# A change to a kernel

A Trainium2 kernel in Tile. Each change is traced through the code before it is run; then its result is given, and at the end why.

## The inputs

From the reference program:

~~~python
D_MODEL = 4096
BATCH = 1
SEQ = 256
DEPTH = 1
MIX_WIDTH = D_MODEL
CONV_WIDTH_CH = MIX_WIDTH // 2
ATTN_HEADS = 16
HEAD_DIM = 128
ATTN_WIDTH = ATTN_HEADS * HEAD_DIM
CONV_KERNEL = 31
DILATED_PATTERNS = ((128, 1), (512, 4), (2048, 16))
ATTN_BLOCK = 128
REL_BUCKETS = 32
REL_MAX_DISTANCE = 1024
NORM_EPS = 1e-6
LN_EPS = 1e-5
NEG_INF = -1e30
IN_SPLITS = (CONV_WIDTH_CH, CONV_WIDTH_CH, CONV_WIDTH_CH,
             ATTN_WIDTH, ATTN_WIDTH, ATTN_WIDTH, ATTN_WIDTH)
IN_WIDTH = sum(IN_SPLITS)
kernel_name = "hybrid_conformer_conv_dilated_window_attn_encoder"
_drawn_inputs = setup_inputs
def setup_inputs(seed: int = 0) -> dict:
    key = jax.random.key(seed)
    ks = jax.random.split(key, 12)
    f32 = jnp.float32
    x = jax.random.normal(ks[0], (BATCH, SEQ, D_MODEL), f32)
    norm_g = 1.0 + 0.02 * jax.random.normal(ks[1], (DEPTH, D_MODEL), f32)
    w_in = jax.random.normal(ks[2], (DEPTH, D_MODEL, IN_WIDTH), f32) * D_MODEL ** -0.5
    q_norm_g = 1.0 + 0.02 * jax.random.normal(ks[3], (DEPTH, HEAD_DIM), f32)
    k_norm_g = 1.0 + 0.02 * jax.random.normal(ks[4], (DEPTH, HEAD_DIM), f32)
    rel_bias = 0.5 * jax.random.normal(ks[5], (REL_BUCKETS, ATTN_HEADS), f32)
    conv_w = jax.random.normal(ks[6], (DEPTH, CONV_KERNEL, CONV_WIDTH_CH), f32) * CONV_KERNEL ** -0.5
    conv_b = 0.02 * jax.random.normal(ks[7], (DEPTH, CONV_WIDTH_CH), f32)
    conv_ln_g = 1.0 + 0.02 * jax.random.normal(ks[8], (DEPTH, CONV_WIDTH_CH), f32)
    conv_ln_b = 0.02 * jax.random.normal(ks[9], (DEPTH, CONV_WIDTH_CH), f32)
    w_out = jax.random.normal(ks[10], (DEPTH, MIX_WIDTH, D_MODEL), f32) * MIX_WIDTH ** -0.5
    return {"x": x, "norm_g": norm_g, "w_in": w_in, "q_norm_g": q_norm_g, "k_norm_g": k_norm_g,
            "rel_bias": rel_bias, "conv_w": conv_w, "conv_b": conv_b, "conv_ln_g": conv_ln_g,
            "conv_ln_b": conv_ln_b, "w_out": w_out}
def setup_inputs(seed=0):
    import zlib
    import numpy as np
    out = dict(_drawn_inputs(seed))
    spreads = {}
    factors = {'norm_g': 7.086,
     'q_norm_g': 8.0,
     'k_norm_g': 8.0,
     'conv_b': 5.978,
     'conv_ln_g': 8.0,
     'conv_ln_b': 8.0}
    for name, (base, spread) in spreads.items():
        noise = np.random.default_rng([zlib.crc32(name.encode()), seed]).standard_normal(out[name].shape)
        drawn = base * np.exp(spread * noise) if base else spread * noise
        out[name] = __import__('jax').numpy.asarray(drawn.astype(out[name].dtype))
    for name, factor in factors.items():
        out[name] = (out[name] * factor).astype(out[name].dtype)
    return out
~~~

## The kernel

This version passes the check below.

~~~python
import math
from collections import deque
from contextlib import ExitStack
import numpy as np
import concourse.bass as bass
import concourse.tile as tile
from concourse import mybir
from concourse._compat import with_exitstack
F32 = mybir.dt.float32
F32R = mybir.dt.float32r
AF = mybir.ActivationFunctionType
ALU = mybir.AluOpType
AX = mybir.AxisListType
P = 128
S = 256
D = 4096
KT = D // P
NH = 16
DH = 128
CW = 2048
TAPS = 31
MID = TAPS // 2
NORM_EPS = 1e-6
LN_EPS = 1e-5
SCALE = DH ** -0.5
NEG = -1e30
RB = 32
NDEL = 2 * S
DVE_STEP, ACT_STEP = 950, 1400
AHEAD = 3
RAW = 3
XN_LOAD = {1 + (5 * c + 1) // 2: c for c in range(8)}
XN_SQUARE = {n + 5 + s: (c, s) for n, c in XN_LOAD.items() for s in range(2)}
EVAC_TABLE = {"conv": AF.Sigmoid, "agv": AF.Silu, "gate": AF.Silu}
C_VAL, C_GLU, C_GATE, C_Q, C_K, C_V, C_AG = (2048 * i for i in range(7))
GROUPS = [("conv", cb, C_GLU + 512 * cb, C_VAL + 512 * cb) for cb in range(4)]
for _hg in range(4):
    GROUPS.append(("agv", _hg, C_AG + 512 * _hg, C_V + 512 * _hg))
    GROUPS.append(("qk", _hg, C_Q + 512 * _hg, C_K + 512 * _hg))
GROUPS += [("gate", gp, C_GATE + 1024 * gp, C_GATE + 1024 * gp + 512) for gp in range(2)]
N_IN = len(GROUPS)
GROUPS += [("out", og, 1024 * og, 1024 * og + 512) for og in range(4)]
VECS = {"conv_b": 0, "ln_g": 16, "ln_b": 32, "q_g": 48, "k_g": 49}
def _relative():
    bucket, pattern = np.zeros(NDEL, np.int64), np.zeros(NDEL, np.float32)
    half, exact, dmax = RB // 2, RB // 4, 1024
    for m in range(NDEL):
        d = m - (S - 1)
        n = abs(d)
        if n < exact:
            b = n
        else:
            b = exact + int(
                np.float32(np.log(np.float32(n) / np.float32(exact)))
                / np.float32(math.log(dmax / exact))
                * np.float32(half - exact)
            )
            b = min(b, half - 1)
        b += half if d > 0 else 0
        bucket[m] = b
        c = int(n <= 64) + int(n % 4 == 0 and n <= 256) + int(n % 16 == 0 and n <= 1024)
        pattern[m] = math.log(c) if c else NEG
    return bucket, pattern
class Lane:
    def __init__(self, width):
        self.gens = deque()
        self.width = width
    def add(self, gen):
        self.gens.append(gen)
    def step(self, left):
        spent = 0
        for gen in list(self.gens)[: self.width]:
            if min(left) <= 0:
                break
            try:
                cost = next(gen) or 0
            except StopIteration:
                self.gens.remove(gen)
                continue
            cost = cost if isinstance(cost, tuple) else (cost, 0)
            for i in range(2):
                left[i] -= cost[i]
            spent += sum(cost)
        return spent
@with_exitstack
def layer_kernel(
    ctx: ExitStack,
    tc: tile.TileContext,
    x,
    x_cols,
    w,
    vecs,
    conv_w,
    bias_rows,
    out,
):
    nc = tc.nc
    xs = x[0].rearrange("(s p) d -> p s d", p=P)
    const = ctx.enter_context(tc.tile_pool(name="const", bufs=1))
    sb = ctx.enter_context(tc.tile_pool(name="sb", bufs=1))
    ps = ctx.enter_context(tc.tile_pool(name="ps", bufs=1, space=bass.MemoryType.PSUM))
    def t4(name):
        return sb.tile([P, 4, 256], F32, tag="c4", bufs=15, name=name)
    def t2(name):
        return sb.tile([P, 512], F32, tag="t2", bufs=6, name=name)
    def h2(name):
        return t2(name).rearrange("p (a b) -> p a b", a=2)
    def side(name):
        return ps.tile([P, 512], F32, tag="side", bufs=4, name=name)
    ones = const.tile([P, P], F32, name="ones")
    nc.vector.memset(ones, 1.0 / CW)
    def rsqrt(src, shape, mul, eps, name):
        n = int(np.prod(shape[1:]))
        tag = "rs_small" if n <= 32 else "rs_big"
        v = sb.tile(shape, F32, tag=tag, bufs=6, name=name + "v")
        r = sb.tile(shape, F32, tag=tag, bufs=6, name=name + "r")
        t = sb.tile(shape, F32, tag=tag, bufs=6, name=name + "t")
        cost = 60 + n
        nc.vector.tensor_scalar(v, src, mul, eps, op0=ALU.mult, op1=ALU.add)
        yield cost
        nc.scalar.activation(r, v, AF.Sqrt)
        yield
        nc.vector.reciprocal(r, r)
        nc.vector.tensor_mul(t, r, r)
        yield 3 * cost
        nc.vector.tensor_mul(t, t, v)
        nc.vector.tensor_scalar(t, t, -0.5, 1.5, op0=ALU.mult, op1=ALU.add)
        nc.vector.tensor_mul(r, r, t)
        yield 3 * cost
        return r
    warm = const.tile([P, 1], F32, name="warm")
    first_x = const.tile([P, KT + S], F32, name="first_x")
    g_cols = first_x[:, 0:KT]
    vec_cols = const.tile([P, 50], F32, name="vec_cols")
    def col(nm, i=0):
        return vec_cols[:, VECS[nm] + i : VECS[nm] + i + 1]
    n_pairs = KT // 2
    groups, n_in = GROUPS, N_IN
    NG = len(groups)
    raw_tiles = {}
    def load_pair(j, cuts=(0, 2048), between=None):
        g, jj = divmod(j, n_pairs)
        if g >= NG:
            return
        if groups[g][0] == "out":
            jj = (jj + n_pairs // 2) % n_pairs
        rt = sb.tile([P, 2048], F32, tag="raw", bufs=RAW, name=f"raw{j}")
        raw_tiles[j] = rt.rearrange("p (k c) -> p k c", k=2)
        for lo, hi in zip(cuts, cuts[1:]):
            nc.sync.dma_start(rt[:, lo:hi], w[g, jj, :, lo:hi])
            if between and hi == 1024:
                between()
    w_split = {}
    def split_w(n):
        if n >= NG * KT:
            return
        j, kk = divmod(n, 2)
        src = raw_tiles[j][:, kk]
        wh = sb.tile([P, 1024], F32R, tag="wh", bufs=AHEAD + 1, name=f"wh{n}")
        wl = sb.tile([P, 1024], F32R, tag="wl", bufs=AHEAD + 1, name=f"wl{n}")
        if n:
            nc.scalar.copy(wh, src)
            nc.vector.tensor_sub(wl, src, wh.bitcast(F32))
        else:
            a, b = slice(0, 512), slice(512, 1024)
            nc.vector.tensor_copy(wh[:, a], src[:, a])
            split_x(0)
            nc.scalar.copy(wh[:, b], src[:, b])
            for c in (a, b):
                nc.vector.tensor_sub(wl[:, c], src[:, c], wh[:, c].bitcast(F32))
        w_split[n] = (wh, wl)
        if kk == 1:
            del raw_tiles[j]
            load_pair(j + RAW)
    xh, xl = {}, {}
    def new_split(k, nm):
        h = sb.tile([P, S], F32R, tag="xh", bufs=KT, name=f"{nm}h{k}")
        l = sb.tile([P, S], F32R, tag="xl", bufs=KT, name=f"{nm}l{k}")
        return h, l
    ss = const.tile([P, 2, 8], F32, name="ss")
    xT, x_chunks = {}, {}
    def load_xT(k0, n, queue):
        t = t4(f"xT{k0}")
        queue.dma_start(
            t[:, :n, :].rearrange("p a b -> p (a b)"),
            x_cols[:, KT + S * k0 : KT + S * (k0 + n)],
        )
        for i in range(n):
            xT[k0 + i] = t[:, i, :]
    def load_x(c):
        t = t4(f"x{c}").rearrange("p a b -> p (a b)").rearrange("p (s d) -> p s d", s=2)
        nc.sync.dma_start(t, xs[:, :, 512 * c : 512 * c + 512])
        x_chunks[c] = t
    def square_x(c, s):
        junk = t2(f"junk{c}_{s}")
        nc.scalar.activation(
            junk, x_chunks[c][:, s, :], AF.Square, accum_out=ss[:, s, c : c + 1]
        )
    def split_x(k):
        h, l = new_split(k, "x")
        src = xT.pop(k)
        nc.scalar.activation(h, src, AF.Copy, scale=g_cols[:, k : k + 1])
        nc.vector.scalar_tensor_tensor(
            l, src, g_cols[:, k : k + 1], h.bitcast(F32), op0=ALU.mult, op1=ALU.subtract
        )
        xh[k], xl[k] = h, l
    state = {}
    def finish_rstd():
        tot = const.tile([P, 2], F32, name="sstot")
        nc.vector.reduce_sum(tot, ss, axis=AX.X)
        r = yield from rsqrt(tot, [P, 2], 1.0 / D, NORM_EPS, "rx")
        keep = const.tile([P, 2], F32, name="rstd")
        nc.vector.tensor_copy(keep, r)
        state["rstd"] = [keep[:, s : s + 1] for s in range(2)]
    gqk = const.tile([P, 1], F32, name="gqk")
    wT = const.tile([P, 16, TAPS], F32, name="wT")
    bias_dram = tc.dram_tile([NH, NDEL], F32, name="bias_dram")
    def setup_gen():
        for _ in range(8):
            yield
        nc.sync.dma_start(vec_cols, vecs)
        nc.sync.dma_start(wT.rearrange("p a b -> p (a b)"), conv_w)
        for _ in range(4):
            yield
        nc.vector.tensor_mul(gqk, col("q_g"), col("k_g"))
        yield
        tb = t4("tb").rearrange("p a b -> p (a b)")[0:NH, :]
        nc.sync.dma_start(tb, bias_rows)
        for _ in range(4):
            yield
        nc.vector.tensor_add(tb[:, :NDEL], tb[:, :NDEL], tb[:, NDEL:])
        nc.sync.dma_start(bias_dram, tb[:, :NDEL])
        yield 600
    aT, cT, mixA = {}, {}, {}
    conv_ready = {}
    def backwards(ap):
        *lead, (step, n) = ap.ap
        return bass.AP(
            tensor=ap.tensor, offset=ap.offset + (n - 1) * step, ap=[*lead, [-step, n]]
        )
    def turn(tile_, name, flip=False):
        tmp = t4(name)
        src = tile_.rearrange("p a b -> p (a b)")
        flat = tmp.rearrange("p a b -> p (a b)")
        for s in range(2):
            nc.vector.transpose(flat[:, 512 * s : 512 * s + 512], src[:, 512 * s : 512 * s + 512])
            yield 620
        blocks = flat.rearrange("p (s t b x) -> p s t b x", s=2, t=4, b=4)
        dst = src.rearrange("p (t s a x) -> p s t a x", t=4, s=2, a=4)
        for b in range(4):
            for a in range(4):
                v = blocks[32 * a : 32 * a + 32, :, :, b, :]
                to = 3 - a if flip else a
                nc.scalar.copy(
                    dst[32 * b : 32 * b + 32, :, :, to, :], backwards(v) if flip else v
                )
                if a % 2 == 1:
                    yield 0, 620
    def glu_post(cb, a):
        yield
        yield from turn(a, f"turn_a{cb}")
        aT[cb] = a
        conv_ready[cb] = True
    def conv_gen(cb):
        while cb not in conv_ready:
            yield
        a = aT[cb]
        c = cT[cb] = t4(f"cT{cb}")
        for tp in range(0, 4, 2):
            for t in (tp, tp + 1):
                ch = 4 * cb + t
                nc.vector.tensor_scalar(
                    c[:, t, :], a[:, t, :], wT[:, ch, MID : MID + 1], col("conv_b", ch),
                    op0=ALU.mult, op1=ALU.add,
                )
                yield 335
            for k in range(TAPS):
                sh = k - MID
                if sh == 0:
                    continue
                lo, hi = max(0, -sh), min(S, S - sh)
                for t in (tp, tp + 1):
                    ch = 4 * cb + t
                    nc.vector.scalar_tensor_tensor(
                        c[:, t, lo:hi], a[:, t, lo + sh : hi + sh], wT[:, ch, k : k + 1],
                        c[:, t, lo:hi], op0=ALU.mult, op1=ALU.add,
                    )
                    yield 335
    def bcast4(ap):
        return bass.AP(tensor=ap.tensor, offset=ap.offset, ap=[ap.ap[0], [0, 4], [1, S]])
    def channel_mean(srcs, name):
        tot = sb.tile([P, S], F32, tag="rs_big", bufs=6, name=name + "tot")
        for i, make in enumerate(srcs):
            v = make()
            if i:
                part = sb.tile([P, S], F32, tag="rs_big", bufs=6, name=f"{name}p{i}")
            else:
                part = tot
            nc.vector.reduce_sum(part, v.rearrange("p t s -> p s t"), axis=AX.X)
            yield 1135
            if i:
                nc.vector.tensor_add(tot, tot, part)
                yield 335
        yield
        yield
        pm = side(name + "pm")
        nc.tensor.matmul(pm[:, :S], ones, tot, start=True, stop=True)
        yield
        return pm
    conv_done = {}
    def ln_gen():
        pm = yield from channel_mean([lambda cb=cb: cT[cb] for cb in range(4)], "mu")
        mu = sb.tile([P, S], F32, tag="rs_big", bufs=6, name="mu")
        nc.scalar.copy(mu, pm[:, :S])
        yield
        for cb in range(4):
            nc.vector.tensor_sub(cT[cb], cT[cb], bcast4(mu))
            yield 1135
        def square(cb):
            sq = t4(f"sq{cb}")
            nc.scalar.activation(sq, cT[cb], AF.Square)
            return sq
        pv = yield from channel_mean([lambda cb=cb: square(cb) for cb in range(4)], "va")
        r = yield from rsqrt(pv[:, :S], [P, S], 1.0, LN_EPS, "rc")
        for cb in range(4):
            nc.vector.tensor_mul(cT[cb], cT[cb], bcast4(r))
            yield 1135
        for cb in range(4):
            for t in range(4):
                ch = 4 * cb + t
                nc.scalar.activation(
                    cT[cb][:, t, :], cT[cb][:, t, :], AF.Silu,
                    bias=col("ln_b", ch), scale=col("ln_g", ch),
                )
                if t % 2 == 1:
                    yield 900
            conv_done[cb] = True
    mix_ready = {}
    def gate_post(cb, g):
        yield
        yield from turn(g, f"turn_g{cb}")
        while cb not in conv_done:
            yield
        for t in range(4):
            nc.vector.tensor_mul(cT[cb][:, t, :], cT[cb][:, t, :], g[:, t, :])
            mix_ready[NH + 4 * cb + t] = cT[cb][:, t, :]
            yield 335
    def ag_post(hg, ag):
        yield
        yield from turn(ag, f"turn_ag{hg}")
        mixA[hg] = ag
    vt, qt, kt = {}, {}, {}
    qk_ready = {}
    def qk_norm(hg):
        st = sb.tile([P, 16], F32, tag="rs_small", bufs=6, name=f"ssqk{hg}")
        both = (qt[hg], kt[hg])
        for i, src in enumerate(both):
            sq = t4(f"sq{hg}_{i}")
            nc.scalar.activation(sq, src, AF.Square)
            yield 0, 1000
            yield
            for s in range(2):
                o = 8 * i + 4 * s
                v = sq.rearrange("p a b -> p (a b)")[:, 512 * s : 512 * s + 512]
                nc.vector.reduce_sum(
                    st[:, o : o + 4], v.rearrange("p (h d) -> p h d", h=4), axis=AX.X
                )
                yield 600
        r = yield from rsqrt(st, [P, 16], 1.0 / DH, NORM_EPS, f"rqk{hg}")
        for i, src in enumerate(both):
            for s in range(2):
                v = src.rearrange("p a b -> p (a b)")[:, 512 * s : 512 * s + 512]
                v = v.rearrange("p (h d) -> p h d", h=4)
                a = r[:, 8 * i + 4 * s : 8 * i + 4 * s + 4]
                rb = bass.AP(tensor=a.tensor, offset=a.offset, ap=[a.ap[0], [1, 4], [0, DH]])
                nc.vector.tensor_mul(v, v, rb)
                yield 600
        yield from turn(qt[hg], f"turn_q{hg}", flip=True)
        yield from turn(kt[hg], f"turn_k{hg}")
        yield
        nc.vector.tensor_scalar_mul(kt[hg], kt[hg], gqk)
        yield 650
        qk_ready[hg] = True
    def head_gen(hg, hh):
        h = 4 * hg + hh
        hs = slice(DH * hh, DH * hh + DH)
        while hg not in qk_ready:
            yield
        T = sb.tile([P, 384], F32, tag="toep", bufs=2, name=f"T{h}")
        nc.sync.dma_start(
            T,
            bass.AP(
                tensor=bias_dram.tensor,
                offset=bias_dram.offset + h * NDEL,
                ap=[[1, P], [1, 384]],
            ),
        )
        psc = side(f"psc{h}").rearrange("p (i j) -> p i j", i=2)
        for it in range(2):
            nc.tensor.matmul(
                psc[:, it, :], qt[hg][:, hh, P * it : P * it + P], kt[hg][:, hh, :],
                start=True, stop=True,
            )
        yield
        pr = t2(f"pr{h}")
        pi = pr.rearrange("p (i j) -> p i j", i=2)
        window = bass.AP(tensor=T.tensor, offset=T.offset + P, ap=[T.ap[0], [-P, 2], [1, 256]])
        nc.vector.scalar_tensor_tensor(pi, psc, SCALE, window, op0=ALU.mult, op1=ALU.add)
        nm = sb.tile([P, 2], F32, tag="st", bufs=8, name=f"nm{h}")
        z = sb.tile([P, 2], F32, tag="st", bufs=8, name=f"z{h}")
        nc.vector.reduce_max(nm, pi, axis=AX.X, negate=True)
        yield 1200
        for it in range(2):
            nc.scalar.activation(
                pi[:, it, :], pi[:, it, :], AF.Exp,
                bias=nm[:, it : it + 1], accum_out=z[:, it : it + 1],
            )
        yield 0, 700
        nc.vector.reciprocal(z, z)
        for it in range(2):
            nc.vector.tensor_scalar_mul(pi[:, it, :], pi[:, it, :], z[:, it : it + 1])
        yield 600
        tmp = t2(f"turn_p{h}")
        nc.vector.transpose(tmp, pr)
        yield 620
        blocks = tmp.rearrange("p (i j b x) -> p j i b x", i=2, j=2, b=4)
        dst = pr.rearrange("p (j i a x) -> p j i a x", j=2, i=2, a=4)
        for b in range(4):
            for a in range(4):
                nc.scalar.copy(
                    dst[32 * b : 32 * b + 32, :, :, 3 - a, :],
                    backwards(blocks[32 * a : 32 * a + 32, :, :, b, :]),
                )
            yield 0, 800
        yield
        pT = pr.rearrange("p (j i) -> p j i", j=2)
        po = side(f"po{h}")
        for jt in range(2):
            nc.tensor.matmul(
                po[:, :S], vt[hg][:, jt, hs], pT[:, jt, :], start=jt == 0, stop=jt == 1
            )
        yield
        m = mixA[hg][:, hh, :]
        nc.vector.tensor_mul(m, m, po[:, :S])
        mix_ready[h] = m
        yield 400
    mh, ml = {}, {}
    progress = {"in": -1}
    def mix_split_gen():
        for kk in range(KT):
            while not (kk in mix_ready and progress["in"] >= kk + 2):
                yield
            h, l = new_split(kk, "m")
            src = mix_ready[kk]
            nc.scalar.copy(h, src)
            nc.vector.tensor_sub(l, src, h.bitcast(F32))
            mh[kk], ml[kk] = h, l
            yield 335
    fg, mix_lane, conv_lane = Lane(3), Lane(1), Lane(1)
    fg.add(setup_gen())
    for cb in range(4):
        conv_lane.add(conv_gen(cb))
    conv_lane.add(ln_gen())
    mix_lane.add(mix_split_gen())
    left = [0, 0]
    def pump():
        for i, quota in enumerate((DVE_STEP, ACT_STEP)):
            left[i] = min(left[i] + quota, quota)
        mix_lane.step(left)
        fg.step(left)
        for _ in range(8):
            if not conv_lane.step(left):
                break
    xr_tiles = {}
    def add_out(g, e, s, acc, queues=(nc.sync,)):
        c, n = groups[g][2 + e], 512 // len(queues)
        for i, queue in enumerate(queues):
            t = xr_tiles[(g, e)][:, s, n * i : n * i + n]
            nc.vector.tensor_add(t, t, acc[:, n * i : n * i + n])
            queue.dma_start(out[0][P * s : P * s + P, c + n * i : c + n * i + n], t)
    def evacuate(g, e, accs):
        kind, idx = groups[g][:2]
        rstd = state.get("rstd")
        if kind == "out":
            for s in range(2):
                add_out(g, e, s, accs[s])
            return
        if kind == "conv" and e == 1:
            pair = state["sig"]
        else:
            tile_ = t4(f"{kind}{idx}_{e}")
            pair = tile_.rearrange("p a b -> p (a b)").rearrange("p (s c) -> p s c", s=2)
        for s in range(2):
            t = pair[:, s, :]
            if kind == "conv" and e == 0:
                nc.scalar.activation(t, accs[s], AF.Sigmoid, scale=rstd[s])
                state["sig"], state["sig_tile"] = pair, tile_
            elif kind == "conv":
                nc.vector.scalar_tensor_tensor(t, accs[s], rstd[s], t, op0=ALU.mult, op1=ALU.mult)
            elif kind == "gate" or (kind == "agv" and e == 0):
                nc.scalar.activation(t, accs[s], AF.Silu, scale=rstd[s])
            elif s == 0:
                nc.vector.tensor_scalar_mul(t, accs[s], rstd[s])
            else:
                nc.scalar.activation(t, accs[s], AF.Copy, scale=rstd[s])
        if kind == "conv" and e == 1:
            fg.add(glu_post(idx, state["sig_tile"]))
        elif kind == "gate":
            fg.add(gate_post(2 * idx + e, tile_))
        elif kind == "agv" and e == 0:
            fg.add(ag_post(idx, tile_))
        elif kind == "agv":
            vt[idx] = pair
        elif kind == "qk" and e == 0:
            qt[idx] = tile_
        elif kind == "qk":
            kt[idx] = tile_
            fg.add(qk_norm(idx))
            for hh in range(4):
                fg.add(head_gen(idx, hh))
    accs = {}
    def last_products(n):
        g, k = divmod(n, KT)
        wh, wl = (t[:, 512:] for t in w_split[n])
        for s in range(2):
            a = accs[(g, 1)][s]
            hs, ls = (t[:, P * s : P * s + P] for t in (mh[k], ml[k]))
            nc.tensor.matmul(a, hs, wh, start=False, stop=False)
            nc.tensor.matmul(a, ls, wh, start=False, stop=False)
            nc.tensor.matmul(a, hs, wl, start=False, stop=True)
            add_out(g, 1, s, a, (nc.scalar, nc.sync) if s else (nc.sync,))
    def products(n, e, part):
        g, k = divmod(n, KT)
        if k == 0 and part == 0:
            accs[(g, e)] = [
                ps.tile([P, 512], F32, tag="acc", bufs=4, name=f"acc{g}_{e}_{s}") for s in range(2)
            ]
        if g < n_in:
            h, l = xh[k], xl[k]
        else:
            while k not in mh:
                pump()
            h, l = mh[k], ml[k]
        wp = w_split[n][part][:, 512 * e : 512 * e + 512]
        for s in range(2):
            a = accs[(g, e)][s]
            hs, ls = h[:, P * s : P * s + P], l[:, P * s : P * s + P]
            if part == 0:
                nc.tensor.matmul(a, hs, wp, start=k == 0, stop=False)
                nc.tensor.matmul(a, ls, wp, start=False, stop=False)
            else:
                nc.tensor.matmul(a, hs, wp, start=False, stop=k == KT - 1)
        if part == 1:
            if k == KT - 1:
                evacuate(g, e, accs.pop((g, e)))
            if e == 1:
                del w_split[n]
    nc.scalar.dma_start(first_x, x_cols[:, 0 : KT + S])
    xT[0] = first_x[:, KT:]
    load_pair(0, (0, 512, 1024, 2048), between=lambda: load_xT(1, 1, nc.sync))
    load_xT(2, 2, nc.sync)
    load_pair(1, (0, 1024, 2048))
    load_xT(4, 4, nc.sync)
    load_pair(2)
    load_xT(8, 4, nc.sync)
    nc.scalar.copy(warm, ones[:, 0:1])
    spin = side("spin")
    for _ in range(7):
        nc.tensor.matmul(spin[:, :P], ones, ones, start=True, stop=True)
    split_w(0)
    split_x(1)
    split_w(1)
    for n in range(NG * KT):
        g, k = divmod(n, KT)
        if g == n_in - 1:
            progress["in"] = k
        elif g >= n_in:
            progress["in"] = KT + 2
        if groups[g][0] == "out" and k in (8, 12):
            e = (k - 8) // 4
            c = groups[g][2 + e]
            t = t4(f"xr{g}_{e}").rearrange("p a b -> p (a b)").rearrange("p (s c) -> p s c", s=2)
            nc.sync.dma_start(t, xs[:, :, c : c + 512])
            xr_tiles[(g, e)] = t
        if n == 0:
            for part in range(2):
                for e in range(2):
                    products(n, e, part)
            for m in (2, 3):
                split_x(m)
                split_w(m)
            rstd_steps = finish_rstd()
        else:
            products(n, 0, 0)
            if k == KT - 1:
                products(n, 0, 1)
            if k > 0 and n > 1:
                products(n - 1, 1, 0)
                products(n - 1, 1, 1)
            if n + 3 < KT:
                split_x(n + 3)
            split_w(n + AHEAD)
            if k < KT - 1:
                products(n, 0, 1)
            elif n < NG * KT - 1:
                products(n, 1, 0)
                products(n, 1, 1)
            else:
                last_products(n)
        if n % 4 == 0 and 12 + n < KT:
            load_xT(12 + n, 4, nc.sync)
        if n in XN_LOAD:
            load_x(XN_LOAD[n])
        if n in XN_SQUARE:
            square_x(*XN_SQUARE[n])
        if k == KT - 3 and groups[g][0] in EVAC_TABLE:
            nc.scalar.activation(warm, ones[:, 0:1], EVAC_TABLE[groups[g][0]])
        if 26 <= n <= 28:
            next(rstd_steps)
        elif n == 29:
            list(rstd_steps)
        pump()
def _layout(i):
    def cols(a):
        return a.reshape(-1, P).T
    w_in, w_out = i["w_in"][0], i["w_out"][0]
    n_pairs = KT // 2
    bucket, pattern = _relative()
    w = np.empty((len(GROUPS), n_pairs, P, 2, 2, 512), np.float32)
    for g, (kind, _, *firsts) in enumerate(GROUPS):
        src = w_out if kind == "out" else w_in
        for e, c in enumerate(firsts):
            part = src[:, c : c + 512].reshape(n_pairs, 2, P, 512)
            w[g, :, :, :, e] = part.transpose(0, 2, 1, 3)
    x_cols = i["x"][0].T.reshape(KT, P, S).transpose(1, 0, 2).reshape(P, KT * S)
    vecs = [i[n][0] for n in ("conv_b", "conv_ln_g", "conv_ln_b", "q_norm_g", "k_norm_g")]
    return {
        "x": i["x"],
        "x_cols": np.concatenate([cols(i["norm_g"][0]), x_cols], axis=1),
        "w": w.reshape(len(GROUPS), n_pairs, P, 2048),
        "vecs": np.concatenate([cols(v) for v in vecs], axis=1),
        "conv_w": i["conv_w"][0].T.reshape(16, P, TAPS).transpose(1, 0, 2).reshape(P, -1),
        "bias_rows": np.concatenate(
            [i["rel_bias"].T[:, bucket], np.tile(pattern, (NH, 1))], axis=1
        ),
    }
_OUT = ((1, S, D), "float32")
def kernel(**inputs):
    import concourse.bacc as _bacc
    from concourse.bass_utils import run_bass_kernel_spmd as _run
    nc = _bacc.Bacc("TRN2", target_bir_lowering=False, num_devices=1)
    arrays, args = {}, []
    feed = _layout({name: np.asarray(a) for name, a in inputs.items()})
    for name, a in feed.items():
        a = np.ascontiguousarray(a)
        arrays[f"in_{name}_dram"] = a
        args.append(
            nc.dram_tensor(
                f"in_{name}_dram", a.shape, mybir.dt.from_np(a.dtype), kind="ExternalInput"
            ).ap()
        )
    args.append(
        nc.dram_tensor(
            "out_dram", _OUT[0], mybir.dt.from_np(np.dtype(_OUT[1])), kind="ExternalOutput"
        ).ap()
    )
    with tile.TileContext(nc) as tc, tc.manual_schedule():
        layer_kernel(tc, *args)
    r = _run(nc, [arrays], core_ids=[0])
    return r.results[0]["out_dram"]
~~~

## The check

Each version is built for the chip and then run in the instruction-level simulator with its race detector on. The run must end, and the outputs must be finite and agree with the reference within bounds. A version can fail by a data race, a semaphore race, a deadlock, NaN or inf, wrong values, a read of memory that it has not written, or a refusal by the build. The simulator fills memory that was never written with NaN and refuses most reads of bytes that still belong to an earlier tile. Tile gives a tile its slot at its first write; tiles of one tag take their slots in the order in which the code first writes them, while other ready work may be reordered; a deadlock over slots is found when the kernel is built.

## Change 1, to the kernel above

~~~diff
--- before.py
+++ after.py
@@ -40,6 +40,9 @@
 GROUPS += [("gate", gp, C_GATE + 1024 * gp, C_GATE + 1024 * gp + 512) for gp in range(2)]
 N_IN = len(GROUPS)
 GROUPS += [("out", og, 1024 * og, 1024 * og + 512) for og in range(4)]
+FUSED = (2, 3, 4, 5, 6, 7)
+OUT_ORDER = (0, 1, 2, 8, 3, 9, 4, 10, 5, 11, 6, 12, 7, 13, 14, 15)
+W_SLOTS, W_MORE = 8, 2
 VECS = {"conv_b": 0, "ln_g": 16, "ln_b": 32, "q_g": 48, "k_g": 49}
 def _relative():
     bucket, pattern = np.zeros(NDEL, np.int64), np.zeros(NDEL, np.float32)
@@ -92,7 +95,7 @@
     vecs,
     conv_w,
     bias_rows,
-    out,
+    y,
 ):
     nc = tc.nc
     xs = x[0].rearrange("(s p) d -> p s d", p=P)
@@ -143,7 +146,7 @@
         if g >= NG:
             return
         if groups[g][0] == "out":
-            jj = (jj + n_pairs // 2) % n_pairs
+            jj = (OUT_ORDER[jj] + n_pairs // 2) % n_pairs
         rt = sb.tile([P, 2048], F32, tag="raw", bufs=RAW, name=f"raw{j}")
         raw_tiles[j] = rt.rearrange("p (k c) -> p k c", k=2)
         for lo, hi in zip(cuts, cuts[1:]):
@@ -151,13 +154,12 @@
             if between and hi == 1024:
                 between()
     w_split = {}
+    def ws(name):
+        return sb.tile([P, 1024], F32R, tag="ws", bufs=W_SLOTS, name=name)
     def split_w(n):
-        if n >= NG * KT:
-            return
         j, kk = divmod(n, 2)
         src = raw_tiles[j][:, kk]
-        wh = sb.tile([P, 1024], F32R, tag="wh", bufs=AHEAD + 1, name=f"wh{n}")
-        wl = sb.tile([P, 1024], F32R, tag="wl", bufs=AHEAD + 1, name=f"wl{n}")
+        wh, wl = ws(f"wh{n}"), ws(f"wl{n}")
         if n:
             nc.scalar.copy(wh, src)
             nc.vector.tensor_sub(wl, src, wh.bitcast(F32))
@@ -446,16 +448,47 @@
         yield 400
     mh, ml = {}, {}
     progress = {"in": -1}
+    mx = {}
     def mix_split_gen():
         for kk in range(KT):
             while not (kk in mix_ready and progress["in"] >= kk + 2):
                 yield
+            j, odd = divmod(kk, 2)
+            if j in FUSED:
+                if odd:
+                    yield from mix_fuse(j)
+                continue
             h, l = new_split(kk, "m")
             src = mix_ready[kk]
             nc.scalar.copy(h, src)
             nc.vector.tensor_sub(l, src, h.bitcast(F32))
             mh[kk], ml[kk] = h, l
             yield 335
+    def mix_fuse(j):
+        a0, a1 = mix_ready[2 * j], mix_ready[2 * j + 1]
+        a11, a21, a12, a22 = a0[:, :P], a0[:, P:], a1[:, :P], a1[:, P:]
+        sums = t2(f"mix_sums{j}")
+        s1, s2, s3, s4 = (sums[:, P * i : P * i + P] for i in range(4))
+        nc.vector.tensor_add(s1, a21, a22)
+        nc.vector.tensor_sub(s2, s1, a11)
+        yield 400
+        nc.vector.tensor_sub(s3, a11, a21)
+        nc.vector.tensor_sub(s4, a12, s2)
+        yield 400
+        b0, b1 = new_split(2 * j, "m"), new_split(2 * j + 1, "m")
+        more = sb.tile([P, 2, 512], F32R, tag="c4", bufs=15, name=f"mx{j}")
+        parts = [[b[:, :P] for b in b0], [b[:, P:] for b in b0], b1]
+        parts.append([more[:, i, : 3 * P] for i in range(2)])
+        for (h, l), src in zip(parts, (a11, s1, a1, sums[:, P:])):
+            nc.scalar.copy(h, src)
+            nc.vector.tensor_sub(l, src, h.bitcast(F32))
+            yield 300, 300
+        names = {"a11": parts[0], "s1": parts[1]}
+        names["a12"] = [b[:, :P] for b in b1]
+        names["a22"] = [b[:, P:] for b in b1]
+        for i in range(3):
+            names[f"s{i + 2}"] = [more[:, hl, P * i : P * i + P] for hl in range(2)]
+        mx[j] = names
     fg, mix_lane, conv_lane = Lane(3), Lane(1), Lane(1)
     fg.add(setup_gen())
     for cb in range(4):
@@ -477,14 +510,10 @@
         for i, queue in enumerate(queues):
             t = xr_tiles[(g, e)][:, s, n * i : n * i + n]
             nc.vector.tensor_add(t, t, acc[:, n * i : n * i + n])
-            queue.dma_start(out[0][P * s : P * s + P, c + n * i : c + n * i + n], t)
+            queue.dma_start(y[0][P * s : P * s + P, c + n * i : c + n * i + n], t)
     def evacuate(g, e, accs):
         kind, idx = groups[g][:2]
         rstd = state.get("rstd")
-        if kind == "out":
-            for s in range(2):
-                add_out(g, e, s, accs[s])
-            return
         if kind == "conv" and e == 1:
             pair = state["sig"]
         else:
@@ -519,28 +548,13 @@
             for hh in range(4):
                 fg.add(head_gen(idx, hh))
     accs = {}
-    def last_products(n):
-        g, k = divmod(n, KT)
-        wh, wl = (t[:, 512:] for t in w_split[n])
-        for s in range(2):
-            a = accs[(g, 1)][s]
-            hs, ls = (t[:, P * s : P * s + P] for t in (mh[k], ml[k]))
-            nc.tensor.matmul(a, hs, wh, start=False, stop=False)
-            nc.tensor.matmul(a, ls, wh, start=False, stop=False)
-            nc.tensor.matmul(a, hs, wl, start=False, stop=True)
-            add_out(g, 1, s, a, (nc.scalar, nc.sync) if s else (nc.sync,))
     def products(n, e, part):
         g, k = divmod(n, KT)
         if k == 0 and part == 0:
             accs[(g, e)] = [
                 ps.tile([P, 512], F32, tag="acc", bufs=4, name=f"acc{g}_{e}_{s}") for s in range(2)
             ]
-        if g < n_in:
-            h, l = xh[k], xl[k]
-        else:
-            while k not in mh:
-                pump()
-            h, l = mh[k], ml[k]
+        h, l = xh[k], xl[k]
         wp = w_split[n][part][:, 512 * e : 512 * e + 512]
         for s in range(2):
             a = accs[(g, e)][s]
@@ -555,6 +569,179 @@
                 evacuate(g, e, accs.pop((g, e)))
             if e == 1:
                 del w_split[n]
+    class Out:
+        def __init__(self):
+            self.live = 0
+            self.in_ws = W_SLOTS
+            self.parts = {}
+            self.todo = deque()
+            for u in range((NG - n_in) * n_pairs):
+                og, slot = divmod(u, n_pairs)
+                j = OUT_ORDER[slot]
+                make = self.split_fused if j in FUSED else self.split_plain
+                self.todo.extend((n, f, u) for n, f in make(u))
+        def tile(self, name):
+            self.live += 1
+            if self.live <= W_SLOTS:
+                return ws(name)
+            return sb.tile([P, 1024], F32R, tag="c4", bufs=15, name=name)
+        def step(self, most=W_SLOTS):
+            if not self.todo or self.live + self.todo[0][0] > most:
+                return False
+            _, f, u = self.todo.popleft()
+            f()
+            if not self.todo or self.todo[0][2] != u:
+                j = n_in * n_pairs + u
+                del raw_tiles[j]
+                load_pair(j + RAW)
+            return True
+        def split_plain(self, u):
+            def part(k):
+                src = raw_tiles[n_in * n_pairs + u][:, k]
+                h, l = self.tile(f"oh{u}_{k}"), self.tile(f"ol{u}_{k}")
+                nc.scalar.copy(h, src)
+                nc.vector.tensor_sub(l, src, h.bitcast(F32))
+                self.parts[(u, k)] = (h, l)
+            return [(2, lambda k=k: part(k)) for k in range(2)]
+        def split_fused(self, u):
+            kept = {}
+            def halves(name):
+                return self.tile(name).rearrange("p (a c) -> p a c", a=2)
+            def both(name, src):
+                h, l = halves(f"{name}h{u}"), halves(f"{name}l{u}")
+                nc.scalar.copy(h, src)
+                return h, l
+            def low(h, l, src):
+                nc.vector.tensor_sub(l, src, h.bitcast(F32))
+            def keep(names, h, l):
+                for i, nm in enumerate(names):
+                    self.parts[(u, nm)] = (h[:, i, :], l[:, i, :])
+            def one():
+                r = raw_tiles[n_in * n_pairs + u].rearrange("p k (e c) -> p (k e) c", e=2)
+                kept["r"] = r
+                t13 = kept["t13"] = t4(f"t13_{u}").rearrange("p a b -> p (a b)").rearrange(
+                    "p (a c) -> p a c", a=2
+                )
+                nc.vector.tensor_sub(t13, r[:, 1:4:2, :], r[:, 0:2, :])
+                h, l = both("b", r[:, 0:3:2, :])
+                low(h, l, r[:, 0:3:2, :])
+                keep(("b11", "b21"), h, l)
+            def two():
+                r, t13 = kept["r"], kept["t13"]
+                t24 = kept["t24"] = t4(f"t24_{u}").rearrange("p a b -> p (a b)").rearrange(
+                    "p (a c) -> p a c", a=2
+                )
+                h, l = both("t13", t13)
+                nc.vector.tensor_sub(t24[:, 0, :], r[:, 3, :], t13[:, 0, :])
+                low(h, l, t13)
+                keep(("t1", "t3"), h, l)
+            def three():
+                r, t24 = kept["r"], kept["t24"]
+                nc.vector.tensor_sub(t24[:, 1, :], r[:, 2, :], t24[:, 0, :])
+                hl = halves(f"b22_{u}")
+                nc.scalar.copy(hl[:, 0, :], r[:, 3, :])
+                low(hl[:, 0, :], hl[:, 1, :], r[:, 3, :])
+                self.parts[(u, "b22")] = (hl[:, 0, :], hl[:, 1, :])
+            def four():
+                h, l = both("t24", kept["t24"])
+                low(h, l, kept["t24"])
+                keep(("t2", "t4"), h, l)
+            return [(2, one), (2, two), (1, three), (2, four)]
+        def bank(self, og, name, tag):
+            return ps.tile([P, 512], F32, tag=tag, bufs=4, name=f"{name}_{og}")
+        def triple(self, acc, a, b, start, stop):
+            nc.tensor.matmul(acc, a[0], b[0], start=start, stop=False)
+            nc.tensor.matmul(acc, a[1], b[0], start=False, stop=False)
+            nc.tensor.matmul(acc, a[0], b[1], start=False, stop=stop)
+        def before(self):
+            while self.step(W_SLOTS + W_MORE):
+                pass
+        def run(self):
+            for og in range(NG - n_in):
+                self.group(og)
+        def group(self, og):
+            tags = ("side", "acc") if og % 2 == 0 else ("acc", "side")
+            g = n_in + og
+            one = {n: self.bank(og, n, tags[0]) for n in ("c11", "c21", "c12", "c22")}
+            more = None
+            fused_left = len(FUSED)
+            for slot, j in enumerate(OUT_ORDER):
+                u = og * n_pairs + slot
+                if slot == 9:
+                    for e in range(2):
+                        c = groups[g][2 + e]
+                        t = t4(f"xr{g}_{e}").rearrange("p a b -> p (a b)")
+                        t = t.rearrange("p (s c) -> p s c", s=2)
+                        nc.sync.dma_start(t, xs[:, :, c : c + 512])
+                        xr_tiles[(g, e)] = t
+                if j in FUSED:
+                    if more is None:
+                        more = {n: self.bank(og, n, tags[1]) for n in ("m1", "m5", "m6", "m7")}
+                    first, last = fused_left == len(FUSED), fused_left == 1
+                    self.fused(u, j, one, more, first, last)
+                    fused_left -= 1
+                    if last:
+                        self.add_more(g, more)
+                else:
+                    self.plain(g, u, j, one, slot == 0, slot == n_pairs - 1)
+        def fused(self, u, j, one, more, first, last):
+            while j not in mx:
+                pump()
+            a = mx[j]
+            rows = (
+                (more["m1"], "a11", "b11", 0), (one["c11"], "a12", "b21", 2),
+                (more["m5"], "s1", "t1", 0), (more["m7"], "s3", "t3", 2),
+                (one["c12"], "s4", "b22", 1),
+                (more["m6"], "s2", "t2", 0), (one["c21"], "a22", "t4", 2),
+            )
+            for i, (acc, an, bn, freed) in enumerate(rows):
+                self.before()
+                own = acc in more.values()
+                self.triple(acc, a[an], self.parts.pop((u, bn)), own and first, own and last)
+                self.live -= freed
+                if i in (2, 5):
+                    pump()
+        def plain(self, g, u, j, one, first, last):
+            for k in (2 * j, 2 * j + 1):
+                while k not in mh:
+                    pump()
+            if last:
+                for e in range(2):
+                    for s in range(2):
+                        for k in range(2):
+                            self.before()
+                            self.plain_block(u, j, k, s, e, one, False, k == 1)
+                        end = g == NG - 1 and (s, e) == (1, 1)
+                        add_out(g, e, s, one[f"c{s + 1}{e + 1}"],
+                                (nc.scalar, nc.sync) if end else (nc.sync,))
+                for k in range(2):
+                    del self.parts[(u, k)]
+                self.live -= 4
+                return
+            for k in range(2):
+                for e in range(2):
+                    self.before()
+                    for s in range(2):
+                        self.plain_block(u, j, k, s, e, one, first and k == 0, False)
+                del self.parts[(u, k)]
+                self.live -= 2
+                pump()
+        def plain_block(self, u, j, k, s, e, one, start, stop):
+            h, l = mh[2 * j + k], ml[2 * j + k]
+            a = (h[:, P * s : P * s + P], l[:, P * s : P * s + P])
+            b = tuple(t[:, 512 * e : 512 * e + 512] for t in self.parts[(u, k)])
+            self.triple(one[f"c{s + 1}{e + 1}"], a, b, start, stop)
+        def add_more(self, g, more):
+            r = [[xr_tiles[(g, e)][:, s, :] for e in range(2)] for s in range(2)]
+            m1, u, v = t2(f"m1s{g}"), t2(f"us{g}"), t2(f"vs{g}")
+            nc.scalar.copy(m1, more["m1"])
+            nc.vector.tensor_add(r[0][1], r[0][1], more["m5"])
+            nc.vector.tensor_add(r[1][1], r[1][1], more["m5"])
+            nc.vector.tensor_add(u, m1, more["m6"])
+            nc.vector.tensor_add(v, u, more["m7"])
+            for dst, src in ((r[0][0], m1), (r[0][1], u), (r[1][0], v), (r[1][1], v)):
+                nc.vector.tensor_add(dst, dst, src)
+    out = Out()
     nc.scalar.dma_start(first_x, x_cols[:, 0 : KT + S])
     xT[0] = first_x[:, KT:]
     load_pair(0, (0, 512, 1024, 2048), between=lambda: load_xT(1, 1, nc.sync))
@@ -570,18 +757,10 @@
     split_w(0)
     split_x(1)
     split_w(1)
-    for n in range(NG * KT):
+    for n in range(n_in * KT):
         g, k = divmod(n, KT)
         if g == n_in - 1:
             progress["in"] = k
-        elif g >= n_in:
-            progress["in"] = KT + 2
-        if groups[g][0] == "out" and k in (8, 12):
-            e = (k - 8) // 4
-            c = groups[g][2 + e]
-            t = t4(f"xr{g}_{e}").rearrange("p a b -> p (a b)").rearrange("p (s c) -> p s c", s=2)
-            nc.sync.dma_start(t, xs[:, :, c : c + 512])
-            xr_tiles[(g, e)] = t
         if n == 0:
             for part in range(2):
                 for e in range(2):
@@ -599,14 +778,15 @@
                 products(n - 1, 1, 1)
             if n + 3 < KT:
                 split_x(n + 3)
-            split_w(n + AHEAD)
+            if n + AHEAD < n_in * KT:
+                split_w(n + AHEAD)
+            else:
+                out.step()
             if k < KT - 1:
                 products(n, 0, 1)
-            elif n < NG * KT - 1:
+            else:
                 products(n, 1, 0)
                 products(n, 1, 1)
-            else:
-                last_products(n)
         if n % 4 == 0 and 12 + n < KT:
             load_xT(12 + n, 4, nc.sync)
         if n in XN_LOAD:
@@ -620,6 +800,8 @@
         elif n == 29:
             list(rstd_steps)
         pump()
+    progress["in"] = KT + 2
+    out.run()
 def _layout(i):
     def cols(a):
         return a.reshape(-1, P).T
~~~

### Trace

1. The diff, hunk by hunk.
 - Constants `FUSED`, `OUT_ORDER`, `W_SLOTS=8`, `W_MORE=2` are added. `out` becomes `y`, so that `out = Out()` can be used.
 - `load_pair` permutes the out row pairs by `OUT_ORDER`. Tags wh/wl (4+4 slots) become `ws` (8 slots).
 - `mix_split_gen` sends pairs 2..7 to `mix_fuse`, which uses tags t2, xh, xl and c4.
 - `last_products` and the out branches go. The `pump()` wait on `mh` moves into class `Out`.
 - `Out` splits weights into ws/c4 tiles and multiplies into PSUM tags `side` and `acc`, four banks each. `add_more` combines the results.
 - The main loop stops at `n_in * KT` = 448, then calls `out.run()`.

2. Is the algebra right? The raw layout is k*1024 + e*512, so r0..r3 = B11, B12, B21, B22. `t13` = (B12-B11, B22-B12), t2 = B22-T1, t4 = B21-T2. On the A side, s1 = A21+A22, s2 = s1-A11, s3 = A11-A21, s4 = A12-s2. With M1 = A11·B11, C11 = M1+A12·B21. With u = M1+M6, C12 = u+M5+s4·B22. With v = u+M7, C21 = v+A22·t4 and C22 = v+M5. `add_more` adds m1, u, v, v and m5 to those cells. This is the seven-product form with T4's sign turned, so the values agree.

3. Do rows and operands match? `(OUT_ORDER[jj] + 8) % 16` loads pair j's rows, and `group` uses the same `OUT_ORDER[slot]`. The `names` entries cover b0's halves (a11, s1), b1 (a12, a22) and three 128-column pieces of `more`; all are written by `parts` first. `mx[j]` is published after the last of them.

4. Accumulation flags. Each c bank starts once (slot 0, k=0). The Trainium skill's PSUM page says a start clears written-bits over the whole bank; every bank here holds one group. m banks start at slot 2 and stop at slot 12, `add_more` runs after that, and xr is loaded at slot 9. Each VectorE instruction takes one PSUM input. This closes.

5. xh/xl reuse. x tile kk is last read at step kk+1 of group 13. `new_split` for pair j runs once progress >= 2j+3, after x[2j+1]'s last read at step 2j+2. No hazard here.

6. Who else uses `side`? `psc` and `po` in `head_gen`, `pm` in `ln_gen`, and the early warm-up bank `spin`. In group 0, `tags = ("side", "acc")`, so c11, c21, c12, c22 take all four side slots. Slot 0 is plain with j=0; mh[0] and mh[1] exist, so its wait does not pump. Both e and both s of k=0 are written before the first `pump()`. Those slots are released only after slot 15's `add_out`. Question: is every `po` already emitted at step 447?

7. When does hg 3 become ready? qk3 is group 11, ending at n=383, where `qk_norm(3)` is added and gets its first call in that pump. Its calls: 8 (squares, sums), 4 (rsqrt), 4 (scalings), 10+10 (turns), 2, then the end: 39. In `fg`, `Lane.step` makes at most one call per generator per pump, so qk_ready comes no earlier than n=421. Older fg work would only delay it.

8. Calls of one head: c1 psc (0), c2 1200 DVE, c3 700 ACT, c4 600, c5 620, c6-c9 800 ACT each, c10 empty, c11 `po`, c12 400, c13 end. Lane width is 3, so head 15 enters only after head 12 ends.

9. Budgets (DVE 950, ACT 1400 per pump, mix lane first). The conv lane is taken as empty; anything left there only delays. `mix_split_gen` does kk 0..3 at 418..421, then pairs of six calls (400, 400, then 300/300 four times) from 423.
 - 421: h12, h13 c1. 422: h12 c2, DVE -250. 423: h12 c3, h13 c2, DVE -900. 424: mix only, DVE -350.
 - 425, 426: h12 c4, c5. 427: h12 c6, h13 c3, ACT -400. 428: h12 c7. 429: h12 c8, h13 c4. 430: h12 c9, h13 c5.
 - 431: h12 c10, h13 c6, h14 c1. 432: h12 c11, h13 c7, h14 c2, DVE -550. 433: h12 c12. 434: h12 ends, h13 c8, h14 c3, ACT -400.

10. Head 15 is in the lane from 435.
 - 435: h13 c9, h14 c4, DVE -50. 436: h13 c10, h14 c5, DVE -120. h15 is not reached in either.
 - 437: h13 c11, h14 c6, h15 c1. 438: h13 c12, h14 c7, h15 c2, DVE -950.
 - 439: DVE is exactly 0, and `min(left) <= 0` stops everything. 440: h14 c8, h15 c3, ACT -400. 441: h14 c9, ACT -100, h15 not reached.
 - 442: h15 c4. 443: c5. 444: c6. 445: c7. 446: c8. 447: c9.
 The loop ends with c10 and c11 of head 15 outstanding, so `po15` is not yet emitted.

11. What follows in `out.run()`? Slot 0, k=0 writes all four c banks. The pump after it gives h15 c10; the pump after k=1 reaches c11, whose `po = side(...)` matmul needs a fifth side slot. Slots go in code order at first write, so it waits for a c bank. That bank waits for slot 15's `add_out`, after the slot 12 products, which need mx[7], hence mix_ready[15], hence `po15`. This is a cycle. In the old code acc and side never exchanged roles, so a late head could still get its bank.

12. The ws/c4 side: `step` admits work only while `live` plus its tiles fits 10, and frees are counted per consumed product. Fused units need 2+2+1+2, freed 2, 0, 2, 1, 2. No earlier failure shows.

13. Weighing: algebra, flags and xh reuse hold. The side banks are taken about two pumps before the last head's `po` is emitted, and the cycle is then certain on every schedule. The count's margin is small, but lane backlog would only lengthen it. The forecast is a slot deadlock found at build.

Verdict before the run: it deadlocks (chance of passing: 12 in 100).

### Result

The version deadlocked.

~~~text
DeadlockException: Deadlock detected!
Tile t13_2_9750 (needed by I-9751, InstTensorTensor from kernel.py::625) is waiting for a slot of tag 'c4' of pool 'sb' (bufs=15); all of that tag's slots are held by agv3_0_7579, agv3_1_7598, cT0_1086, cT1_2022, cT2_2999, cT3_3940, gate0_0_8917, gate0_1_8936, gate1_0_9710, gate1_1_9729, mx2_9163, mx3_9311, mx4_9468, mx5_9646, turn_g0_9677.
Tile po15_9795 (needed by I-9796, InstMatmult from kernel.py::441) is waiting for a slot of tag 'side' of pool 'ps' (bufs=4); all of that tag's slots are held by c11_0_9740, c12_0_9742, c21_0_9741, c22_0_9743.
Tile raw229_9833 (needed by I-9834, InstDMACopy from kernel.py::153) is waiting for a slot of tag 'raw' of pool 'sb' (bufs=3); all of that tag's slots are held by raw226_9638, raw227_9693, raw228_9748.
If the tiles on a line above must be live at the same time, raise bufs= for their tag or give some of them another tag.
  line 849, in kernel: with tile.TileContext(nc) as tc, tc.manual_schedule():
~~~

## Trying a fix

Steps 10 and 11 found the `side` cycle: c11_0, c12_0, c21_0 and c22_0 hold its four slots and `po15` needs a fifth. The message also shows tag `c4`, which step 12 passed over. Its 15 slots are held when `t13_2` asks for one. Among them, `turn_g0` and `gate0_0` are freed only by work that later pumps emit, behind that waiting write. `out.run()`, entered with `fg` unfinished, sets off both. This repair is to emit heads and gate turns before the first output tile. `fg` goes one generator at a time, so that `turn_g0` ends before `turn_g1` asks for a `c4` slot; the mix lane must come afterwards, because it waits for the `mix_ready` entries that the heads and gates in `fg` set. More PSUM is not available: side and acc already fill eight banks.

~~~diff
--- before.py
+++ after.py
@@ -802,4 +802,8 @@
         pump()
     progress["in"] = KT + 2
+    fg.width = 1
+    for lane in (conv_lane, fg, mix_lane):
+        while lane.gens:
+            lane.step([DVE_STEP, ACT_STEP])
     out.run()
 def _layout(i):
~~~

`po15` now precedes c11_0, and `turn_g0` ends before another `c4` tile is written. After `fg` nine `c4` tiles stay: agv3_0, four cT and mx2 to mx5. The mix lane leaves only six mx tiles. The risk is in the output phase: beyond eight live tiles `Out.tile` uses `c4`, beside t13, t24 and two xr tiles, so it may wait, but earlier matmuls free those slots. Numerical bounds of the seven-product form are also untested. Chance of passing: 77 in 100.

The patched version passed the check.

The run confirms that, with the drain, neither wait is left for the check; it was not run on a chip. The patch cures the fault but over-orders: all gate and mix work precedes `out.run()`, giving up that overlap. "before the first output tile" is too strong: the loop's `out.step()` already writes output weights. Neither `fg.width = 1` nor the lane order was tested alone.

## Why change 1 failed

The rule is the check's own: a tile takes its slot at its first write, in code order within its tag, so a holder must be releasable without anything that stands behind the waiting tile. Before the change the output accumulators used only `acc`, so a late head could still get a `side` bank. The output weights had `wh` and `wl`, so `c4` carried neither them nor `t13`, `t24` or the `mx` tiles.

On a chip. The build stops while the instructions are being ordered, so no program exists and nothing reaches a chip.

The trace in hindsight. Step 11 decided it, with step 6: `side` is held by four c banks while `po15` is outstanding.

Step 12 is false in "No earlier failure shows": `t13_2` (9750) precedes `po15` (9795), and all 15 `c4` slots were held. The step counted `live` only; `t13` and `t24` come from `t4` outside it. Its "freed 2, 0, 2, 1, 2" also leaves out two rows, though the sum is right: the seven rows free 0, 2, 0, 2, 1, 0, 2.

Step 9 rested on a guess, an empty conv lane. The result settles that `po15` comes after the c banks, not the exact pump of each head call. The patched version passed with the algebra, the flags and the reuse of xh and xl unchanged, as steps 2, 4 and 5 had them.

To carry over. When a change lends a PSUM tag to long-lived accumulators, check that every other user of that tag whose result those accumulators need has had its first write already, or can still get a slot that they do not hold. Count scratch tiles of a shared tag that a hand-kept live counter leaves out.
